# A change to a kernel

A Trainium2 kernel in Tile for eight cores. Each change is traced through the code before it is run; then its result is given, and at the end why.

## The reference

~~~python
import jax, jax.numpy as jnp
from jax import lax
import numpy as np
D_MODEL = 1024
BATCH = 1
SEQ = 512
DEPTH = 2
CHUNK = 64
EXPAND = 2
D_INNER = EXPAND * D_MODEL
POOL_WINDOWS = (2, 4, 8, 16)
N_POOL_GROUPS = len(POOL_WINDOWS)
POOL_GROUP = D_INNER // N_POOL_GROUPS
HGRN_HEAD_DIM = 128
HGRN_HEADS = D_INNER // HGRN_HEAD_DIM
N_MIXERS = 2
N_POOL_LAYERS = (DEPTH + 1) // 2
N_HGRN_LAYERS = DEPTH // 2
EPS = 1e-6
kernel_name = "hybrid_pool_hgrn2_stream_encoder"
def rms_norm(x, g):
    xf = x.astype(jnp.float32)
    y = xf * lax.rsqrt(jnp.mean(xf * xf, axis=-1, keepdims=True) + EPS)
    return (y * g.astype(jnp.float32)).astype(x.dtype)
def multiscale_pool(v):
    T = v.shape[1]
    vf = v.astype(jnp.float32)
    cs = jnp.cumsum(vf, axis=1)
    pos = jnp.arange(T, dtype=jnp.float32)
    outs = []
    for g, w in enumerate(POOL_WINDOWS):
        lo, hi = g * POOL_GROUP, (g + 1) * POOL_GROUP
        c = cs[..., lo:hi]
        prev = jnp.pad(c[:, :-w], ((0, 0), (w, 0), (0, 0)))
        cnt = jnp.minimum(pos + 1.0, float(w))[None, :, None]
        outs.append((c - prev) / cnt - vf[..., lo:hi])
    return jnp.stack(outs, axis=2).astype(v.dtype)
def pool_mixer(h, w_in, w_grp, scale, w_out):
    B, T, _ = h.shape
    u = h @ w_in
    v, gate = jnp.split(u, 2, axis=-1)
    p = multiscale_pool(v)
    m = jnp.einsum('btgc,gcd->btgd', p, w_grp).reshape(B, T, D_INNER) * scale
    return (m * jax.nn.silu(gate)) @ w_out
def hgrn2_chunk_scan(q, k, v, b):
    _, Bn, H, C, dk = q.shape
    dv = v.shape[-1]
    causal = jnp.tril(jnp.ones((C, C), dtype=bool))
    def step(S, xs):
        qc, kc, vc, bc = xs
        diff = bc[:, :, :, None, :] - bc[:, :, None, :, :]
        diff = jnp.where(causal[None, None, :, :, None], diff, -jnp.inf)
        A = jnp.einsum('bhtd,bhsd,bhtsd->bhts', qc, kc, jnp.exp(diff))
        o = (jnp.einsum('bhts,bhsv->bhtv', A, vc)
             + jnp.einsum('bhtd,bhdv->bhtv', qc * jnp.exp(bc), S))
        b_last = bc[:, :, -1:, :]
        S = (jnp.exp(b_last[:, :, 0, :])[..., None] * S
             + jnp.einsum('bhsd,bhsv->bhdv', kc * jnp.exp(b_last - bc), vc))
        return S, o
    S0 = jnp.zeros((Bn, H, dk, dv), jnp.float32)
    _, o = lax.scan(step, S0, (q, k, v, b))
    return o
def hgrn2_mixer(h, w_in, lb, norm_g, w_out):
    B, T, _ = h.shape
    N = T // CHUNK
    u = h @ w_in
    q, fz, i, gate = jnp.split(u, 4, axis=-1)
    fz = fz.astype(jnp.float32)
    lbf = lb.astype(jnp.float32)
    log_f = jnp.logaddexp(jnp.log(lbf), jnp.log1p(-lbf) + jax.nn.log_sigmoid(fz))
    k = (1.0 - lbf) * jax.nn.sigmoid(-fz)
    def to_chunks(a):
        return a.astype(jnp.float32).reshape(B, N, CHUNK, HGRN_HEADS, HGRN_HEAD_DIM).transpose(1, 0, 3, 2, 4)
    qc, kc, vc, lfc = to_chunks(q), to_chunks(k), to_chunks(i), to_chunks(log_f)
    bc = jnp.cumsum(lfc, axis=3)
    o = hgrn2_chunk_scan(qc, kc, vc, bc)
    o = o.transpose(1, 0, 3, 2, 4).reshape(B, T, HGRN_HEADS, HGRN_HEAD_DIM)
    o = o * lax.rsqrt(jnp.mean(o * o, axis=-1, keepdims=True) + EPS)
    o = (o * norm_g.astype(jnp.float32).reshape(HGRN_HEADS, HGRN_HEAD_DIM)).reshape(B, T, D_INNER)
    o = o.astype(h.dtype)
    return (o * jax.nn.silu(gate)) @ w_out
def setup_float32(seed: int = 0) -> dict:
    key = jax.random.key(0)
    ks = jax.random.split(key, 12)
    f32 = jnp.float32
    x = jax.random.normal(ks[0], (BATCH, SEQ, D_MODEL), f32)
    norm_g = 1.0 + 0.05 * jax.random.normal(ks[1], (DEPTH, D_MODEL), f32)
    pool_w_in = jax.random.normal(ks[2], (N_POOL_LAYERS, D_MODEL, 2 * D_INNER), f32) * D_MODEL ** -0.5
    pool_w_grp = jax.random.normal(ks[3], (N_POOL_LAYERS, N_POOL_GROUPS, POOL_GROUP, POOL_GROUP), f32) * POOL_GROUP ** -0.5
    pool_scale = 1.0 + 0.1 * jax.random.normal(ks[4], (N_POOL_LAYERS, D_INNER), f32)
    pool_w_out = jax.random.normal(ks[5], (N_POOL_LAYERS, D_INNER, D_MODEL), f32) * D_INNER ** -0.5
    hgrn_w_in = jax.random.normal(ks[6], (N_HGRN_LAYERS, D_MODEL, 4 * D_INNER), f32) * D_MODEL ** -0.5
    hgrn_lower_bounds = 0.5 * jax.random.normal(ks[7], (DEPTH, D_INNER), f32)
    hgrn_norm_g = 1.0 + 0.05 * jax.random.normal(ks[8], (N_HGRN_LAYERS, D_INNER), f32)
    hgrn_w_out = jax.random.normal(ks[9], (N_HGRN_LAYERS, D_INNER, D_MODEL), f32) * D_INNER ** -0.5
    final_g = 1.0 + 0.05 * jax.random.normal(ks[10], (D_MODEL,), f32)
    return {"x": x, "norm_g": norm_g, "pool_w_in": pool_w_in, "pool_w_grp": pool_w_grp,
            "pool_scale": pool_scale, "pool_w_out": pool_w_out, "hgrn_w_in": hgrn_w_in,
            "hgrn_lower_bounds": hgrn_lower_bounds, "hgrn_norm_g": hgrn_norm_g,
            "hgrn_w_out": hgrn_w_out, "final_g": final_g}
def reference_float32(x, norm_g, pool_w_in, pool_w_grp, pool_scale, pool_w_out, hgrn_w_in,
              hgrn_lower_bounds, hgrn_norm_g, hgrn_w_out, final_g):
    p = jax.nn.softmax(hgrn_lower_bounds.astype(jnp.float32), axis=0)
    lbs = jnp.cumsum(p, axis=0) - p[0:1]
    h = x
    for layer in range(DEPTH):
        hn = rms_norm(h, norm_g[layer])
        j = layer // N_MIXERS
        if layer % N_MIXERS == 0:
            y = pool_mixer(hn, pool_w_in[j], pool_w_grp[j], pool_scale[j], pool_w_out[j])
        else:
            y = hgrn2_mixer(hn, hgrn_w_in[j], lbs[layer], hgrn_norm_g[j], hgrn_w_out[j])
        h = h + y.astype(h.dtype)
    return rms_norm(h, final_g)
_drawn_inputs = setup_float32
def setup_float32(seed=0):
    import zlib
    import numpy as np
    out = dict(_drawn_inputs(seed))
    spreads = {}
    factors = {}
    for name, (base, spread) in spreads.items():
        noise = np.random.default_rng([zlib.crc32(name.encode()), seed]).standard_normal(out[name].shape)
        drawn = base * np.exp(spread * noise) if base else spread * noise
        out[name] = __import__('jax').numpy.asarray(drawn.astype(out[name].dtype))
    for name, factor in factors.items():
        out[name] = (out[name] * factor).astype(out[name].dtype)
    return out
def setup_inputs():
    return {k: jnp.asarray(v).astype(jnp.bfloat16) for k, v in setup_float32(0).items()}
def reference(**inputs):
    out = reference_float32(**{k: v.astype(jnp.float32) for k, v in inputs.items()})
    return jax.tree.map(lambda v: v.astype(jnp.bfloat16), out)
~~~

## The kernel

This version passes the check below.

~~~python
import numpy as np
import ml_dtypes
import concourse.bass as bass
from concourse import mybir
from concourse.libnrt import PhysicalAddress, get_dma_mask_from_physical, logical_to_physical_core_id
A = mybir.ActivationFunctionType
O = mybir.AluOpType
F = mybir.dt.float32
B = mybir.dt.bfloat16
U8 = mybir.dt.uint8
EPS = 1e-6
GROUPS = [list(range(8))]
LB_FLOOR = 2.0 ** -15
def input_shard_spec():
    quad = ("core_a", "core_b")
    octo = ("core_a", "core_b", "hbm")
    return {
        "pool_w_grp": (None, quad, None, None),
        "pool_w_out": (None, quad, None),
        "pool_scale": (None, quad),
        "hgrn_lower_bounds": (None, octo),
        "hgrn_norm_g": (None, octo),
    }
def _pool_tables():
    tab = np.zeros((8, 128, 416), np.float32)
    for core in range(8):
        g, th = core // 2, core % 2
        w = 2 << g
        for t in range(2):
            for i in range(128):
                pos = t * 256 + th * 128 + i
                cnt = float(min(pos + 1, w))
                tab[core, i, 128 + i] = 1.0
                tab[core, i, t * 256 + i] -= 1.0
                for back in range(min(pos + 1, w)):
                    s = i - back
                    if s >= 0:
                        tab[core, s, t * 256 + i] += 1.0 / cnt
                    else:
                        tab[core, (0, 32 + th * 32)[t] + 32 + s, 384 + t * 16 + i] += 1.0 / cnt
    return (tab * 32.0).astype(ml_dtypes.bfloat16)
def _statics():
    st = np.zeros((128, 480), np.float32)
    pi = np.arange(128)
    st[:, 0:128] = np.eye(128)
    st[:, 128:256] = pi[:, None] % 32 == pi[None, :] % 32
    st[:, 256:384] = pi[:, None] <= pi[None, :]
    for r in range(8):
        for j in range(16):
            st[r * 16 + j, 384 + (r % 2) * 16 + j] = 1.0
    for t in range(2):
        for th in range(2):
            for j in range(16):
                st[(2 * t + th) * 16 + j, 416 + t * 32 + th * 16 + j] = 1.0
    return st.astype(ml_dtypes.bfloat16)
def kernel(tc, ins, outs):
    nc = tc.nc
    tab_d = nc.inline_tensor(_pool_tables(), name="pool_tab")
    st_d = nc.inline_tensor(_statics(), name="static_tab")
    with tc.sbuf_pool(name="w", bufs=1) as wp, tc.sbuf_pool(name="s", bufs=1) as sb, \
            tc.psum_pool(name="ps", bufs=8) as pp:
        with tc.manual_schedule():
            _body(tc, nc, ins, outs[0], tab_d, st_d, wp, sb, pp)
def _body(tc, nc, ins, out, tab_d, st_d, wp, sb, pp):
    sp, act, dve, pool, pe = nc.sync, nc.scalar, nc.vector, nc.gpsimd, nc.tensor
    def ps(dt=F):
        return pp.tile([128, 512 if dt == F else 1024], dt, name="ps", tag="ps")
    xt = [wp.tile([128, 1024], B, name=f"xt{t}") for t in range(2)]
    xh = wp.tile([128, 1024], B, name="xh")
    tab = wp.tile([128, 416], B, name="tab")
    rows = wp.tile([8, 128], B, name="rows")
    rows2 = wp.tile([10, 128], B, name="rows2")
    w_v = wp.tile([128, 8, 512], B, name="w_v", tag="w_v")
    w_g = wp.tile([128, 8, 512], B, name="w_g", tag="w_g")
    w_m = wp.tile([128, 4, 512], B, name="w_m", tag="w_m")
    w_o = wp.tile([128, 4, 1024], B, name="w_o")
    st = wp.tile([128, 480], B, name="st")
    xo = wp.tile([128, 1024], B, name="xo")
    g1q = wp.tile([128, 256], B, name="g1q")
    gfq = wp.tile([128, 256], B, name="gfq")
    w_h = wp.tile([128, 8, 1024], B, name="w_h")
    w_2 = wp.tile([128, 16, 1024], B, name="w_2")
    zeros = sb.tile([128, 512], B, name="zeros")
    xsum = sb.tile([128, 128], F, name="xsum")
    mask = sb.tile([128, 128], U8, name="mask")
    dve.memset(zeros[:], 0.0)
    pool.memset(xh[96:128, :], 0.0)
    wm = ins["pool_w_grp"][0, 0].rearrange("(k p) c -> p k c", p=128)
    act.dma_start(out=xh[0:96, :], in_=ins["x"][0].rearrange("(b r) c -> b r c", r=128)[0:3, 96:128, :])
    act.dma_start(out=w_m[:, 0:2, 0:256], in_=wm[:, 0:2, 0:256])
    pid = sp.partition_id()
    g_off = (pid // 2) * 512
    th_off = (pid % 2) * 128
    sp.dma_start(out=xt[0][:], in_=ins["x"][0, bass.ds(th_off, 128), :])
    sp.dma_start(out=tab[:], in_=tab_d[bass.ds(pid, 1), :, :].rearrange("o p f -> (o p) f"))
    sp.dma_start(out=xt[1][:], in_=ins["x"][0, bass.ds(th_off + 256, 128), :])
    act.dma_start(out=rows[:], in_=ins["norm_g"][0, :].rearrange("(k p) -> k p", p=128))
    wi = ins["pool_w_in"][0].rearrange("(k p) c -> p k c", p=128)
    for n in range(2):
        sp.dma_start(out=w_v[:, :, n * 256:n * 256 + 256], in_=wi[:, :, bass.ds(g_off + n * 256, 256)])
    for n in range(2):
        sp.dma_start(out=w_g[:, :, n * 256:n * 256 + 256], in_=wi[:, :, bass.ds(g_off + 2048 + n * 256, 256)])
    sp.dma_start(out=rows2[0:4, :], in_=ins["pool_scale"][0].rearrange("(k p) -> k p", p=128))
    sp.dma_start(out=rows2[4:8, :], in_=ins["hgrn_lower_bounds"].rearrange("l (h p) -> (l h) p", p=128))
    sp.dma_start(out=rows2[8:10, :], in_=ins["hgrn_norm_g"][0].rearrange("(h p) -> h p", p=128))
    sp.dma_start(out=w_m[:, 2:4, 0:256], in_=wm[:, 2:4, 0:256])
    sp.dma_start(out=w_m[:, :, 256:512], in_=wm[:, :, 256:512])
    wo = ins["pool_w_out"][0].rearrange("(k p) c -> p k c", p=128)
    for n in range(2):
        sp.dma_start(out=w_o[:, :, n * 512:n * 512 + 512], in_=wo[:, :, n * 512:n * 512 + 512])
    sp.dma_start(out=st[:], in_=st_d[:])
    sp.dma_start(out=xo[0:64, :], in_=ins["x"][0].rearrange("(T f) c -> T f c", T=4)[:, bass.ds(pid * 16, 16), :])
    for dst, src in ((g1q, ins["norm_g"][1]), (gfq, ins["final_g"])):
        sp.dma_start(out=dst[:], in_=src.rearrange("(q c) -> q c", q=4).unsqueeze(1).to_broadcast([4, 32, 256]))
    wh = ins["hgrn_w_in"][0].rearrange("(k p) c -> p k c", p=128)
    def load_wh(part):
        sp.dma_start(out=w_h[:, :, part * 256:part * 256 + 256],
                     in_=wh[:, :, bass.ds(pid * 256 + part * 2048, 256)])
    act.preload_act_table_set("abs_reciprocal_sqrt_and_small")
    nhalf = sb.tile([128, 8], F, name="nhalf")
    pool.memset(nhalf[:], -0.5)
    def warm(n):
        if n:
            p = ps()
            for _ in range(n):
                pe.matmul(p[:], zeros[:, 0:128], zeros[:], start=True, stop=True)
    mk = lambda nm, shape, dt: [sb.tile(shape, dt, name=f"{nm}_{u}") for u in range(2)]
    bcum = mk("bcum", [128, 2, 257], F)
    yp = mk("yp", [128, 1024], B)
    yr = [sb.tile([128, 512], B, name=f"yr{i}") for i in range(2)] + [sb.tile([128, 1024], B, name="yr2")]
    hT = mk("hT", [128, 2, 16, 8], B)
    HT = mk("HT", [128, 2, 8, 16, 8], B)
    zs = [mk(f"zs{t}", [128, 8, 32], B) for t in range(2)]
    zr = [mk(f"zr{t}", [128, 8, 32], B) for t in range(2)]
    osb = mk("osb", [128, 256], B)
    oall = mk("oall", [128, 2, 1024], B)
    dve.memset(oall[0][:], 0.0)
    pool.memset(oall[1][:], 0.0)
    pool.memset(xo[64:128, :], 0.0)
    shared = [x[:] for x in (*yr, *HT, *zr[0], *zr[1], *oall)]
    with tc.collective(replica_groups=GROUPS, shared_outs=shared, sems=11) as cc:
        sems = list(cc.sems)
        def exchange(dst, dst_ap, src_ap, **pat):
            s = sems.pop(0)
            inc = cc.remote_dma_broadcast_einops(dst_ap, src_ap, remote_sem=s, **pat)
            cc.wait_inc(s, inc, acquire=[dst[:]])
        ss = sb.tile([128, 3], F, name="ss")
        sp2 = sb.tile([128, 4], F, name="sp2")
        sph = sb.tile([96, 2], F, name="sph")
        junk = sb.tile([128, 1024], B, name="junk")
        junk2 = sb.tile([128, 1024], B, name="junk2")
        r0 = sb.tile([128, 3], F, name="r0")
        cst = sb.tile([128, 18], F, name="cst")
        rr = sb.tile([128, 544], B, name="rr")
        XT = [sb.tile([128, 8, 2, 128], B, name=f"XT_{u}", tag=f"big{u}") for u in range(2)]
        c0, c1 = slice(0, 512), slice(512, 1024)
        def sq_dve(dst, x, n, lo=0):
            dve.scalar_tensor_tensor(junk2[lo:lo + n, 0:x.shape[-1]], x, 1.0, x, O.mult, O.mult, accum_out=dst)
        def sq_act(dst, x, n, lo=0):
            act.activation(junk[lo:lo + n, 0:x.shape[-1]], x, A.Square, accum_out=dst)
        def r_inv(i, n=128):
            act.activation(r0[0:n, i:i + 1], ss[0:n, i:i + 1], A.Abs_reciprocal_sqrt)
        def ss_add(i, parts):
            n = parts.shape[0]
            dve.scalar_tensor_tensor(ss[0:n, i:i + 1], parts[:, 0:1], 1024 * EPS, parts[:, 1:2], O.add, O.add)
        sq_dve(sph[:, 0:1], xh[0:96, c0], 96)
        sq_act(sph[:, 1:2], xh[0:96, c1], 96)
        ss_add(0, sph)
        r_inv(0, 96)
        warm(11)
        pc = ps()
        pe.matmul(pc[:, 0:8], rows[:], tab[0:8, 128:136], start=True, stop=True)
        warm(1)
        sq_dve(sp2[:, 0:1], xt[0][:, c0], 128)
        sq_act(sp2[:, 1:2], xt[0][:, c1], 128)
        ss_add(1, sp2[:, 0:2])
        r_inv(1)
        dve.memset(rr[:, 512:544], 0.0)
        dve.tensor_scalar(rr[0:96, 512:544], tab[0:96, 384:416], r0[0:96, 0:1], None, O.mult)
        dve.tensor_scalar(rr[:, 0:256], tab[:, 0:256], r0[:, 1:2], None, O.mult)
        dve.tensor_scalar(cst[:, 0:8], pc[:, 0:8], 1.0 / 32, None, O.mult)
        sq_dve(sp2[:, 2:3], xt[1][:, c0], 128)
        sq_act(sp2[:, 3:4], xt[1][:, c1], 128)
        def rr1():
            dve.tensor_scalar(rr[:, 256:512], tab[:, 128:384], r0[:, 2:3], None, O.mult)
        for u in range(2):
            pool.memset(bcum[u][:, :, 0:1], 0.0)
        ones = sb.tile([128, 128], B, name="ones")
        pool.memset(ones[:], 1.0)
        epsc = sb.tile([128, 1], F, name="epsc")
        pool.memset(epsc[:], EPS)
        px = {}
        def transp(t):
            for kp in range(4):
                p = ps()
                for i in range(2):
                    k = 2 * kp + i
                    pe.matmul(p[:, i * 256:i * 256 + 256], xt[t][:, k * 128:k * 128 + 128],
                              rr[:, t * 256:t * 256 + 256], start=True, stop=True)
                    c = i * 256 + t * 128
                    pe.matmul(p[:, c:c + 16], xh[:, k * 128:k * 128 + 128],
                              rr[:, 512 + t * 16:528 + t * 16], start=False, stop=True, skip_group_check=True)
                    px[t, k] = p
                for i in range(2):
                    xt_evac(t, 2 * kp + i, 0, 128 if t == 0 else 256)
                if t == 0 and kp == 2:
                    ss_add(2, sp2[:, 2:4])
                    r_inv(2)
        def xt_evac(t, k, lo, hi):
            dst = XT[t][:, k].rearrange("p b c -> p (b c)")[:, lo:hi]
            o = k % 2 * 256
            if k // 2 % 2 == 1:
                dve.tensor_scalar(dst, px[t, k][:, o + lo:o + hi], cst[:, k:k + 1], None, O.mult)
            else:
                act.activation(dst, px[t, k][:, o + lo:o + hi], A.Copy, scale=cst[:, k:k + 1])
        pT = mk("pT", [128, 4, 128], B)
        sg = mk("sg", [128, 4, 128], B)
        z0 = mk("z0", [128, 4, 128], B)
        pv, pg = {}, {}
        def proj0(bank, w, t, x, mts, by_k=False):
            if t not in bank:
                bank[t] = ps()
            dst = {mt: (bank[t], mt * 128) for mt in mts}
            if by_k:
                bank[t, 0] = ps()
                dst[0] = (bank[t, 0], 0)
            for mt, k in ([(mt, k) for k in range(8) for mt in mts] if by_k else [(mt, k) for mt in mts for k in range(8)]):
                p, c = dst[mt]
                pe.matmul(p[:, c:c + 128], w[:, k, mt * 128:mt * 128 + 128], XT[t][:, k, x, :],
                          start=(k == 0), stop=(k == 7))
        def v0_evac(t):
            dst = pT[t][:].rearrange("p a b -> p (a b)")
            if (t, 0) in pv:
                dve.tensor_copy(dst[:, 0:128], pv[t, 0][:, 0:128])
                dve.tensor_copy(dst[:, 128:512], pv[t][:, 128:512])
            else:
                dve.tensor_copy(dst, pv[t][:])
        def g0_evac(t):
            act.activation(sg[t][:].rearrange("p a b -> p (a b)"), pg[t][:], A.Silu)
        def grp(t, mts=(0, 1, 2, 3), pm=None):
            pm = pm or ps()
            for mt in mts:
                for k in range(4):
                    pe.matmul(pm[:, mt * 128:mt * 128 + 128], w_m[:, k, mt * 128:mt * 128 + 128],
                              pT[t][:, k, :], start=(k == 0), stop=(k == 3))
            return pm
        def z0_mul(t, pm, mts=(0, 1, 2, 3)):
            for mt in mts:
                dve.scalar_tensor_tensor(z0[t][:, mt, :], pm[:, mt * 128:mt * 128 + 128], cst[:, 8 + mt:9 + mt],
                                         sg[t][:, mt, :], O.mult, O.mult)
        py0 = {}
        def y0(t, n, ks=(0, 1, 2, 3)):
            if ks[0] == 0:
                py0[t, n] = ps()
            for k in ks:
                pe.matmul(py0[t, n][:], z0[t][:, k, :], w_o[:, k, n * 512:n * 512 + 512],
                          start=(k == 0), stop=(k == 3))
        def y0_half(i):
            p = ps()
            c = 512 + i * 256
            for k in range(4):
                pe.matmul(p[:, 0:256], z0[0][:, k, :], w_o[:, k, c:c + 256], start=(k == 0), stop=(k == 3))
            if i == 0:
                dve.tensor_copy(yp[0][:, c:c + 256], p[:, 0:256])
            else:
                act.activation(yp[0][:, c:c + 256], p[:, 0:256], A.Copy)
        def y0_evac(t, n, eng):
            dst = yp[t][:, n * 512:n * 512 + 512]
            if eng is dve:
                dve.tensor_copy(dst, py0[t, n][:])
            else:
                act.activation(dst, py0[t, n][:], A.Copy)
        def y0_send(t, n=0):
            dst = yr[t * 2 + n]
            w = dst.shape[-1]
            exchange(dst, dst[:], yp[t][:, n * w:n * w + w], rearrange="R (S p) f -> S (R p) f")
        def yr_cols(t, q):
            return yr[q // 2][:, q % 2 * 256:q % 2 * 256 + 256] if t == 0 else yr[2][:, q * 256:q * 256 + 256]
        hn = sb.tile([128, 2, 256], B, name="hn")
        ss1 = sb.tile([128, 2], F, name="ss1")
        ms1 = sb.tile([128, 2], F, name="ms1")
        r1 = sb.tile([128, 2], F, name="r1")
        jk = sb.tile([128, 256], B, name="jk")
        ph, pn, pt = {}, {}, {}
        ident = st[:, 0:128]
        def n_x(t):
            ph[t] = ps()
            for q in range(4):
                pe.matmul(ph[t][q * 32:q * 32 + 32, 0:256], st[:, 416 + t * 32:448 + t * 32],
                          xo[:, q * 256:q * 256 + 256], start=True, stop=False, tile_position=(0, q * 32))
        def n_sum(t):
            for q in range(4):
                pe.matmul(ph[t][q * 32:q * 32 + 32, 0:256], st[:, 384:416], yr_cols(t, q),
                          start=False, stop=True, tile_position=(0, q * 32))
        def n_sq(t):
            act.activation(jk[:], ph[t][:, 0:256], A.Square, accum_out=ss1[:, t:t + 1])
        def n_r(t):
            pn[t] = ps()
            pe.matmul(pn[t][:, 0:1], xsum[:], ss1[:, t:t + 1], start=True, stop=True)
            dve.tensor_scalar(ms1[:, t:t + 1], pn[t][:, 0:1], 1.0 / 1024, EPS, O.mult, O.add)
            pool.tensor_tensor(r1[:, t:t + 1], ms1[:, t:t + 1], nhalf[:, 0:1], O.pow)
        def rsq(dst, src):
            act.activation(dst, src, A.Ln, scale=1.0 / 1024, bias=epsc[:])
            act.activation(dst, dst, A.Exp, scale=-0.5)
        def n_rx(t):
            pn[t] = ps()
            pe.matmul(pn[t][:, 0:1], xsum[:], ss1[:, t:t + 1], start=True, stop=True)
            rsq(r1[:, t:t + 1], pn[t][:, 0:1])
        def n_hn(t):
            dve.scalar_tensor_tensor(hn[:, t, :], ph[t][:, 0:256], r1[:, t:t + 1], g1q[:], O.mult, O.mult)
        def n_tr(t):
            for c in range(2):
                p = pt[t, c] = ps(B)
                pe.transpose(p[:, 0:128], hn[:, t, c * 128:c * 128 + 128], ident)
        def n_send(t):
            dst = hT[t][:].rearrange("p a j (q c) -> p c q (a j)", c=2)
            for c in range(2):
                srcp = pt[t, c][:, 0:128].rearrange("p (q f) -> p q f", q=4)
                if t == 1:
                    dve.tensor_copy(dst[:, c], srcp)
                else:
                    act.activation(dst[:, c], srcp, A.Copy)
            exchange(HT[t], HT[t][:].rearrange("p a r j k -> p a r (j k)"),
                     hT[t][:].rearrange("p a j k -> p a (j k)"), repeat="R p a f -> S p a R f")
        ldiff = sb.tile([128, 2], F, name="ldiff")
        ltan = sb.tile([128, 2], F, name="ltan")
        lbv = sb.tile([128, 2], F, name="lbv")
        om = sb.tile([128, 2], F, name="om")
        lnom = sb.tile([128, 2], F, name="lnom")
        nlnom = sb.tile([128, 2], F, name="nlnom")
        ngf = sb.tile([128, 2], F, name="ngf")
        transp(0)
        proj0(pv, w_v, 0, 0, (0, 1), True)
        rr1()
        for k in range(8):
            xt_evac(0, k, 128, 256)
        transp(1)
        proj0(pv, w_v, 0, 0, (2, 3))
        v0_evac(0)
        proj0(pg, w_g, 0, 1, (0, 1))
        act.preload_act_table_set("silu_and_others")
        proj0(pv, w_v, 1, 1, (0,))
        pc2 = ps()
        pe.matmul(pc2[:, 0:10], rows2[:], tab[0:10, 128:138], start=True, stop=True)
        dve.tensor_scalar(cst[:, 8:18], pc2[:, 0:10], 1.0 / 32, None, O.mult)
        pool.tensor_tensor(ldiff[:], cst[:, 14:16], cst[:, 12:14], O.subtract)
        act.activation(ltan[:], ldiff[:], A.Tanh, scale=0.5)
        pool.tensor_scalar(lbv[:], ltan[:], 0.5, 0.5, O.mult, O.add)
        pool.tensor_scalar(lbv[:], lbv[:], LB_FLOOR, None, O.max)
        pool.tensor_scalar(om[:], ltan[:], -0.5, 0.5, O.mult, O.add)
        pool.tensor_scalar(om[:], om[:], LB_FLOOR, None, O.max)
        proj0(pg, w_g, 0, 1, (2, 3))
        g0_evac(0)
        pm0 = grp(0, (0, 1))
        z0_mul(0, pm0, (0, 1))
        pm0 = grp(0, (2, 3))
        z0_mul(0, pm0, (2, 3))
        proj0(pv, w_v, 1, 1, (1,))
        y0(0, 0)
        y0_evac(0, 0, dve)
        y0_send(0, 0)
        proj0(pv, w_v, 1, 1, (2,))
        y0_half(0)
        y0_half(1)
        y0_send(0, 1)
        dve.tensor_copy(w_h[:, 0, 0:257:256], yp[0][:, 767:1024:256])
        load_wh(1)
        load_wh(0)
        proj0(pv, w_v, 1, 1, (3,))
        v0_evac(1)
        n_x(0)
        n_x(1)
        dve.tensor_copy(xsum[:], st[:, 128:256])
        pool.tensor_copy(mask[:], st[:, 256:384])
        proj0(pg, w_g, 1, 0, (0,))
        n_sum(0)
        n_sq(0)
        proj0(pg, w_g, 1, 0, (1,))
        n_r(0)
        n_hn(0)
        proj0(pg, w_g, 1, 0, (2, 3))
        g0_evac(1)
        pm1 = grp(1, (0, 1))
        n_tr(0)
        n_send(0)
        pm2 = grp(1, (2, 3))
        act.preload_act_table_set("natural_log_exp_and_others")
        act.activation(lnom[:], om[:], A.Ln)
        z0_mul(1, pm1, (0, 1))
        z0_mul(1, pm2, (2, 3))
        dve.tensor_copy(w_h[:, 0, 512:513], hT[0][:, 1, 15, 7:8])
        load_wh(2)
        y0(1, 0, (0, 1))
        y0(1, 0, (2, 3))
        y0_evac(1, 0, dve)
        y0(1, 1)
        y0_evac(1, 1, act)
        y0_send(1)
        dve.tensor_copy(w_h[:, 0, 768:769], yp[1][:, 1023:1024])
        load_wh(3)
        dve.tensor_scalar(nlnom[:], lnom[:], -1.0, None, O.mult)
        w2 = ins["hgrn_w_out"][0].rearrange("(k p) c -> p k c", p=128)
        def load_w2(gate, ks):
            dve.tensor_copy(w_2[:, ks[0]:ks[-1] + 2:2, 0:1].rearrange("p a b -> p (a b)"), gate)
            for k in ks:
                sp.dma_start(out=w_2[:, k:k + 2, :], in_=w2[:, k:k + 2, :])
        Hm = [HT[t][:].rearrange("p a r j k -> p k a (r j)") for t in range(2)]
        ra = wp.tile([128, 8, 512], B, name="ra", tag="w_v")
        rb = wp.tile([128, 8, 512], B, name="rb", tag="w_g")
        rc = wp.tile([128, 4, 512], B, name="rc", tag="w_m")
        q1, k1, qi, ki = ([ra[:, 2 * i], ra[:, 2 * i + 1]] for i in range(4))
        eq, AL, sgm, gcl = ([rb[:, 2 * i], rb[:, 2 * i + 1]] for i in range(4))
        vv, ALl = ([rc[:, 2 * i], rc[:, 2 * i + 1]] for i in range(2))
        fcl = mk("fcl", [128, 512], F)
        eL = [sb.tile([128, 2, 512], F, name=f"eL_{u}", tag=f"big{u}") for u in range(2)]
        ee = [x[:, 0] for x in eL]
        Ls = [x[:, 1] for x in eL]
        Ms = mk("Ms", [128, 512], F)
        fd = mk("fd", [128, 164], F)
        fc = mk("fc", [128, 164], F)
        QL = {hs: mk(f"QL{hs}", [128, 256 // hs, hs], B) for hs in (64, 32, 16)}
        KL = {hs: mk(f"KL{hs}", [128, 256 // hs, hs], B) for hs in (64, 32, 16)}
        kT = mk("kT", [128, 512], B)
        U0 = sb.tile([128, 2, 128], B, name="U0")
        S2 = sb.tile([128, 2, 128], B, name="S2")
        S3 = sb.tile([128, 2, 128], B, name="S3")
        sqo = mk("sqo", [128, 512], B)
        zo, rz = eq, AL
        pq, pv1, pg1, po_, pss, pal, pu_, pk_ = ({} for _ in range(8))
        hc = lambda h: slice(h * 256, h * 256 + 256)
        ac = lambda a: slice(a * 128, a * 128 + 128)
        def proj_f(t, h, ks=range(8), p=None):
            p = p or ps()
            for k in ks:
                pe.matmul(p[:, 0:256], w_h[:, k, 256 + h * 128:384 + h * 128], Hm[t][:, k],
                          start=(k == 0), stop=(k == 7))
            return p
        def clamp(t, h, p):
            dve.tensor_scalar(fcl[t][:, hc(h)], p[:, 0:256], -60.0, lnom[:, h:h + 1], O.max, O.subtract)
        def elm_e(t, h):
            act.activation(ee[t][:, hc(h)], fcl[t][:, hc(h)], A.Exp, scale=-1.0, bias=nlnom[:, h:h + 1])
        def elm(t, h):
            elm_e(t, h)
            elm_l(t, h)
        def elm_l(t, h, which=(0, 1)):
            if 0 in which:
                act.activation(Ls[t][:, hc(h)], ee[t][:, hc(h)], A.Ln, bias=1.0)
            if 1 in which:
                act.activation(Ms[t][:, hc(h)], ee[t][:, hc(h)], A.Ln, scale=lbv[:, h:h + 1], bias=1.0)
        def wsum(t, h):
            pool.tensor_tensor(fcl[t][:, hc(h)], fcl[t][:, hc(h)], Ls[t][:, hc(h)], O.add)
        def proj_q(t, h, ks=range(8)):
            if h == 0 and ks[0] == 0:
                pq[t] = ps()
            for k in ks:
                pe.matmul(pq[t][:, hc(h)], w_h[:, k, h * 128:128 + h * 128], Hm[t][:, k],
                          start=(k == 0), stop=(k == 7))
        def proj_g(t, h, ks=range(8)):
            if ks[0] == 0:
                pg1[t, h] = ps()
            c = hc(0)
            for k in ks:
                pe.matmul(pg1[t, h][:, c], w_h[:, k, 768 + h * 128:896 + h * 128], Hm[t][:, k],
                          start=(k == 0), stop=(k == 7))
        def proj_v(t, th, ks=range(8)):
            if ks[0] == 0 and (th == 0 or t == 1):
                pv1.setdefault(t, []).append(ps())
            c = hc(th if t == 0 else 0)
            for k in ks:
                pe.matmul(pv1[t][-1][:, c], Hm[t][:, k, th], w_h[:, k, 512:768], start=(k == 0), stop=(k == 7))
        def v_evac(t, th=None):
            c = slice(0, 512) if th is None else hc(th)
            src = pv1[t][th or 0][:, 0:c.stop - c.start]
            act.activation(vv[t][:, c], src, A.Copy)
        def hcs(hs):
            return slice(hs[0] * 256, hs[-1] * 256 + 256)
        def g_clamp(t, hs=(0, 1)):
            for h in hs:
                dve.tensor_scalar(gcl[t][:, hc(h)], pg1[t, h][:, hc(0)], -60.0, None, O.max)
        def g_exp(t, hs=(0, 1)):
            act.activation(ee[t][:, hcs(hs)], gcl[t][:, hcs(hs)], A.Exp, scale=-1.0)
        def g_sig(t, step, hs=(0, 1)):
            if step == 0:
                act.activation(ee[t][:, hcs(hs)], ee[t][:, hcs(hs)], A.Ln, bias=1.0)
            else:
                act.activation(sgm[t][:, hcs(hs)], ee[t][:, hcs(hs)], A.Exp, scale=-1.0)
        def g_div(t, hs=(0, 1)):
            pool.tensor_tensor(sgm[t][:, hcs(hs)], gcl[t][:, hcs(hs)], sgm[t][:, hcs(hs)], O.mult)
        bc = [x[:, :, 1:257] for x in bcum]
        def cum(t, h):
            dve.tensor_tensor_scan(bc[t][:, h], Ms[t][:, hc(h)], Ls[t][:, hc(h)], 0.0, O.add, O.subtract)
        def refsub(t, h):
            v = bc[t][:, h].rearrange("p (n e) -> p n e", e=16)
            dve.tensor_tensor(Ms[t][:, hc(h)].rearrange("p (n e) -> p n e", e=16), v,
                              v[:, :, 7].unsqueeze(2).to_broadcast([128, 16, 16]), O.subtract)
        def wadd(t, h):
            dve.tensor_tensor(fcl[t][:, hc(h)], fcl[t][:, hc(h)], Ms[t][:, hc(h)], O.add)
        def factors(t, eng, kinds):
            R = bc[t].rearrange("p h (n e) -> p h n e", e=16)[:, :, :, 7]
            bst = bcum[t][:, :, 0:256].rearrange("p h (t e) -> p h t e", e=128)[:, :, :, 0]
            ben = bc[t].rearrange("p h (t e) -> p h t e", e=128)[:, :, :, 127]
            for kind in kinds:
                if kind == 5:
                    eng.tensor_tensor(fd[t][:, 160:164].rearrange("p (h t) -> p h t", h=2), ben, bst, O.subtract)
                    continue
                if kind < 2:
                    ref, g = (bst, ben)[kind], 2
                else:
                    hs = 256 >> kind
                    ref, g = bc[t].rearrange("p h (i e) -> p h i e", e=2 * hs)[:, :, :, hs - 1], 128 // hs
                eng.tensor_tensor(fd[t][:, kind * 32:kind * 32 + 32].rearrange("p (h i n) -> p h i n", h=2, i=g),
                                  R.rearrange("p h (i n) -> p h i n", i=g),
                                  ref.unsqueeze(3).to_broadcast([128, 2, g, 16 // g]), O.subtract)
        def exps(t, h):
            exps_q(t, h)
            exps_k(t, h)
        def exps_q(t, h):
            act.activation(eq[t][:, hc(h)], Ms[t][:, hc(h)], A.Exp)
        def exps_k(t, h):
            act.activation(k1[t][:, hc(h)], fcl[t][:, hc(h)], A.Exp, scale=-1.0)
        def fexps(t):
            act.activation(fd[t][:], fd[t][:], A.Abs)
            act.activation(fc[t][:], fd[t][:], A.Exp, scale=-1.0)
        def dec(t, a):
            return fc[t][:, 160 + a:161 + a]
        def bcf(t, kind, i, lo, hi):
            f = fc[t][:, kind * 32:kind * 32 + 32].rearrange("p (i n) -> p i n", i=i)[:, :, lo:hi]
            return f.unsqueeze(3).to_broadcast([128, i, hi - lo, 16])
        def tok(x, i, lo, hi):
            return x.rearrange("p (i n e) -> p i n e", i=i, e=16)[:, :, lo:hi, :]
        def half(x, th):
            return x.rearrange("p (h t n e) -> p h t n e", h=2, t=2, e=16)[:, :, th]
        def fhalf(t, kind, th):
            f = fc[t][:, kind * 32:kind * 32 + 32].rearrange("p (h t n) -> p h t n", h=2, t=2)[:, :, th]
            return f.unsqueeze(3).to_broadcast([128, 2, 8, 16])
        def mul_q1(t):
            dve.tensor_tensor(q1[t], pq[t][:], eq[t], O.mult)
        def mul_ki(t, eng):
            if t == 0:
                eng.tensor_tensor(tok(ki[t], 1, 0, 32), tok(k1[t], 1, 0, 32), bcf(t, 1, 1, 0, 32), O.mult)
            else:
                eng.tensor_tensor(half(ki[t], 0), half(k1[t], 0), fhalf(t, 1, 0), O.mult)
        def mul_qi(t, eng):
            if t == 1:
                eng.tensor_tensor(tok(qi[t], 1, 0, 32), tok(q1[t], 1, 0, 32), bcf(t, 0, 1, 0, 32), O.mult)
            else:
                eng.tensor_tensor(half(qi[t], 1), half(q1[t], 1), fhalf(t, 0, 1), O.mult)
        def mul_ql(t, hss, eng=pool):
            for hs in hss:
                n, i = hs // 16, 256 // hs
                eng.tensor_tensor(QL[hs][t][:].rearrange("p i (n e) -> p i n e", e=16), tok(q1[t], i, n, 2 * n),
                                   bcf(t, {64: 2, 32: 3, 16: 4}[hs], i, n, 2 * n), O.mult)
        def mul_kl(t, hss, eng=dve):
            for hs in hss:
                n, i = hs // 16, 256 // hs
                eng.tensor_tensor(KL[hs][t][:].rearrange("p i (n e) -> p i n e", e=16), tok(k1[t], i, 0, n),
                                  bcf(t, {64: 2, 32: 3, 16: 4}[hs], i, 0, n), O.mult)
        def kt(t):
            pk = ps(B)
            aa = (0, 1, 2, 3) if t == 0 else (0, 2)
            for i, a in enumerate(aa):
                pe.transpose(pk[:, ac(i)], ki[t][:, ac(a)], ident)
            pk_[t] = pk
        def kt_evac(t):
            n = (512, 256)[t]
            act.activation(kT[t][:, 0:n], pk_[t][:, 0:n], A.Copy)
        def leaf(t):
            pl = ps()
            for a in range(4):
                pe.matmul(pl[:, ac(a)], k1[t][:, ac(a)], q1[t][:, ac(a)], start=True, stop=True)
            pal[t] = pl
        def al_evac(t):
            pl = pal[t]
            dve.copy_predicated(ALl[t].rearrange("p (a b) -> p a b", a=4),
                                mask[:].unsqueeze(1).to_broadcast([128, 4, 128]),
                                pl[:].rearrange("p (a b) -> p a b", a=4))
        def offd(t):
            po = pal[t]
            for hs in (64, 32, 16):
                for i in range(256 // hs):
                    s0 = (i * 2 * hs) % 128
                    c0 = i * 2 * hs + hs
                    pe.matmul(po[s0:s0 + hs, c0:c0 + hs], KL[hs][t][:, i, :], QL[hs][t][:, i, :],
                              start=True, stop=True, skip_group_check=True)
        def vt(t, h, th):
            return vv[t][:, th * 256 + h * 128:th * 256 + h * 128 + 128]
        def state0():
            pu_[0] = ps()
            for a in range(4):
                pe.matmul(pu_[0][:, ac(a)], kT[0][:, ac(a)], vt(0, a // 2, a % 2), start=True, stop=True)
        def state0_evac():
            act.activation(U0[:], pu_[0][:].rearrange("p (h t c) -> p h t c", h=2, t=2)[:, :, 0], A.Copy)
        def state0_s2():
            for h in range(2):
                dve.scalar_tensor_tensor(S2[:, h, :], U0[:, h, :], dec(0, 2 * h + 1), pu_[0][:, ac(2 * h + 1)],
                                         O.mult, O.add)
        def state1():
            pu = ps()
            for h in range(2):
                pe.matmul(pu[:, ac(h)], kT[1][:, ac(h)], vt(1, h, 0), start=True, stop=True)
            return pu
        def state1_s3(pu):
            for h in range(2):
                dve.scalar_tensor_tensor(S3[:, h, :], S2[:, h, :], dec(1, 2 * h), pu[:, ac(h)], O.mult, O.add)
        def o_mm(t, aa=(0, 2, 1, 3)):
            if aa[0] == 0:
                po_[t] = ps()
            p = po_[t]
            for a in aa:
                h, th = a // 2, a % 2
                T = 2 * t + th
                pe.matmul(p[:, ac(a)], vt(t, h, th), ALl[t][:, ac(a)], start=True, stop=(T == 0))
                if T > 0:
                    state = (None, U0, S2, S3)[T][:, h, :]
                    pe.matmul(p[:, ac(a)], state, qi[t][:, ac(a)], start=False, stop=True)
        def o_sq(t, hs=(0, 1)):
            c = slice(hs[0] * 256, hs[-1] * 256 + 256)
            act.activation(sqo[t][:, c], po_[t][:, c], A.Square)
        def o_g(t, hs=(0, 1), g=None):
            g = g or sgm
            for h in hs:
                dve.scalar_tensor_tensor(zo[t][:, hc(h)], po_[t][:, hc(h)], cst[:, 16 + h:17 + h], g[t][:, hc(h)],
                                         O.mult, O.mult)
        def o_gate(t, hs):
            dve.tensor_tensor(zo[t][:, hcs(hs)], zo[t][:, hcs(hs)], rz[t][:, hcs(hs)], O.mult)
        def o_ss(t, hs=(0, 1)):
            c = slice(hs[0] * 256, hs[-1] * 256 + 256)
            pss[t] = ps()
            pe.matmul(pss[t][:, c], ones[:], sqo[t][:, c], start=True, stop=True)
        def o_r(t, step, hs=(0, 1)):
            c = slice(hs[0] * 256, hs[-1] * 256 + 256)
            if step == 0:
                act.activation(Ms[t][:, c], pss[t][:, c], A.Ln, scale=1.0 / 128, bias=epsc[:])
            else:
                act.activation(rz[t][:, c], Ms[t][:, c], A.Exp, scale=-0.5)
        rs = sb.tile([128, 4], F, name="rs")
        dg = sb.tile([128, 256], B, name="dg")
        prz = {}
        def o_ss1(h):
            pss[1 + h] = ps()
            if h == 0:
                pe.matmul(pss[1][:, 0:256], ones[:], sqo[1][:, hc(0)], start=True, stop=True)
            else:
                for a in range(2):
                    pe.matmul(pss[2][:, a:a + 1], sqo[1][:, ac(2 + a)], ones[:, 0:1], start=True, stop=True)
        def o_r1(step):
            if step == 0:
                act.activation(rs[:, 0:2], pss[2][:, 0:2], A.Ln, scale=1.0 / 128, bias=epsc[:])
            else:
                act.activation(rs[:, 2:4], rs[:, 0:2], A.Exp, scale=-0.5)
        def o_diag():
            for a in range(2):
                dve.tensor_scalar(dg[:, ac(a)], ident, rs[:, 2 + a:3 + a], None, O.mult)
        def o_spread():
            prz[1] = ps()
            pe.matmul(prz[1][:, 0:256], ones[:], dg[:], start=True, stop=True)
        def o_gate1():
            dve.tensor_tensor(zo[1][:, hc(1)], zo[1][:, hc(1)], prz[1][:, 0:256], O.mult)
        def o_send(t, h):
            v = lambda x: x[:, hc(h)].rearrange("p (a s j) -> p a s j", a=2, s=8)
            dst = zs[t][h][:].rearrange("p s (a j) -> p a s j", a=2)
            dve.tensor_tensor(dst, v(zo[t]), v((rz, sgm)[t][t]), O.mult)
            exchange(zr[t][h], zr[t][h][:], zs[t][h][:], rearrange="R p S f -> S p R f")
        ss3 = sb.tile([128, 2], F, name="ss3")
        r3 = sb.tile([128, 2], F, name="r3")
        yg = mk("yg", [128, 256], B)
        ssb = sb.tile([128, 2], B, name="ssb")
        py = ph
        def yproj(t, h, rs=range(8)):
            for r in rs:
                for q in range(4):
                    pe.matmul(py[t][q * 32:q * 32 + 32, 0:256], zr[t][h][:, r, :],
                              w_2[:, r * 2 + h, q * 256:q * 256 + 256],
                              start=False, stop=True, tile_position=(0, q * 32), skip_group_check=True)
        def final_a(t):
            act.activation(jk[:], py[t][:, 0:256], A.Square, accum_out=ss3[:, t:t + 1])
            if t == 0:
                dve.tensor_copy(ssb[:, 0:1], ss3[:, 0:1])
                dve.tensor_tensor(ssb[:, 1:2], ss3[:, 0:1], ssb[:, 0:1], O.subtract)
        def final_b(t):
            p2 = ps()
            if t == 0:
                for i in range(2):
                    pe.matmul(p2[:, 0:1], st[:, 128:256], ssb[:, i:i + 1], start=(i == 0), stop=(i == 1))
            else:
                pe.matmul(p2[:, 0:1], xsum[:], ss3[:, t:t + 1], start=True, stop=True)
            dve.tensor_tensor(yg[t][:], py[t][:, 0:256], gfq[:], O.mult)
            act.activation(r3[:, t:t + 1], p2[:, 0:1], A.Abs_reciprocal_sqrt, scale=1.0 / 1024, bias=epsc[:])
            dve.tensor_scalar(osb[t][:], yg[t][:], r3[:, t:t + 1], None, O.mult)
        def gather():
            for arm in tc.SwitchCoreId([mybir.EngineType.Pool], n=128):
                rank = arm.logical % 8
                phys = [logical_to_physical_core_id(arm.logical - rank + r, arm.node_id_4) for r in range(8)]
                to = PhysicalAddress.from_phys(phys[0])
                masks = [get_dma_mask_from_physical(p, phys[0]) for p in phys]
                eng = [e for e in range(16) if masks[rank] >> e & 1]
                for t in range(2):
                    moves = []
                    for i in range(8):
                        q, th = i // 2, i % 2
                        dst = oall[t][rank * 16:rank * 16 + 16, th, q * 256:q * 256 + 256]
                        moves.append(bass.RemoteDMATransfer(
                            dma_engine_mask=sum(1 << e for e in eng[i::8]), srcs=[osb[t][i * 16:i * 16 + 16, :]],
                            dsts=[bass.Dst(dst, rid=to.rid, pnc=to.pnc, write_sem=sems[t].sem)]))
                    cc.remote_dma_fused(moves)
                    if rank == 0:
                        cc.wait_inc(sems[t], sum(m.bit_count() for m in masks), acquire=[oall[t][:]])
        def store(t):
            for th in range(2):
                r0w = t * 256 + th * 128
                (sp if th == 0 else act).dma_start(out=out[0, r0w:r0w + 128, :], in_=oall[t][:, th, :])
        pool.memset(ALl[0], 0.0)
        pool.memset(ALl[1], 0.0)
        p0 = [None, None]
        p1 = [None, None]
        p0[0] = proj_f(0, 0)
        clamp(0, 0, p0[0])
        p0[1] = proj_f(0, 1)
        elm_e(0, 0)
        proj_q(0, 0, (0, 1))
        n_sum(1)
        load_w2(yr[2][:, 0:1], (0,))
        elm_l(0, 0, (0,))
        n_sq(1)
        elm_l(0, 0, (1,))
        clamp(0, 1, p0[1])
        wsum(0, 0)
        proj_q(0, 0, (2, 3, 4, 5))
        n_rx(1)
        elm_e(0, 1)
        proj_q(0, 0, (6, 7))
        cum(0, 0)
        n_hn(1)
        elm_l(0, 1)
        refsub(0, 0)
        wsum(0, 1)
        proj_q(0, 1)
        n_tr(1)
        n_send(1)
        load_w2(hT[1][:, 0, 0, 0:7], (2, 4, 6, 8, 10, 12, 14))
        wadd(0, 0)
        exps(0, 0)
        proj_v(0, 0)
        proj_v(0, 1)
        cum(0, 1)
        factors(0, pool, (1, 2, 3, 4, 0, 5))
        refsub(0, 1)
        wadd(0, 1)
        exps(0, 1)
        fexps(0)
        proj_g(0, 0)
        mul_q1(0)
        mul_ql(0, (64, 32, 16))
        mul_ki(0, dve)
        mul_kl(0, (64,))
        mul_qi(0, pool)
        v_evac(0)
        p1[0] = proj_f(1, 0)
        clamp(1, 0, p1[0])
        mul_kl(0, (32,))
        p1[1] = proj_f(1, 1)
        elm(1, 0)
        clamp(1, 1, p1[1])
        mul_kl(0, (16,))
        elm(1, 1)
        kt(0)
        leaf(0)
        kt_evac(0)
        wsum(1, 0)
        g_clamp(0, (0,))
        cum(1, 0)
        proj_g(0, 1)
        offd(0)
        g_clamp(0, (1,))
        refsub(1, 0)
        wsum(1, 1)
        cum(1, 1)
        exps_q(1, 0)
        g_exp(0, (0,))
        proj_q(1, 0)
        wadd(1, 0)
        refsub(1, 1)
        factors(1, pool, (2, 3, 4, 1))
        factors(1, dve, (0, 5))
        exps_k(1, 0)
        state0()
        exps_q(1, 1)
        wadd(1, 1)
        al_evac(0)
        proj_q(1, 1)
        act.activation(fd[1][:], fd[1][:], A.Abs)
        exps_k(1, 1)
        act.activation(fc[1][:], fd[1][:], A.Exp, scale=-1.0)
        state0_evac()
        g_exp(0, (1,))
        g_sig(0, 0)
        mul_q1(1)
        proj_v(1, 0)
        proj_v(1, 1, (0, 1, 2, 3))
        o_mm(0)
        mul_ki(1, pool)
        mul_kl(1, (64, 32, 16))
        mul_ql(1, (64, 32))
        mul_ql(1, (16,), dve)
        mul_qi(1, pool)
        v_evac(1, 0)
        kt(1)
        leaf(1)
        kt_evac(1)
        o_sq(0)
        g_sig(0, 1)
        proj_v(1, 1, (4, 5, 6, 7))
        v_evac(1, 1)
        pu1 = state1()
        state0_s2()
        offd(1)
        state1_s3(pu1)
        al_evac(1)
        o_ss(0)
        o_r(0, 0)
        g_div(0, (0,))
        g_div(0, (1,))
        o_r(0, 1)
        o_g(0, (0,))
        o_g(0, (1,))
        proj_g(1, 0, (0, 1, 2, 3, 4))
        o_mm(1, (0, 2, 1, 3))
        o_sq(1, (0,))
        o_sq(1, (1,))
        proj_g(1, 0, (5, 6, 7))
        o_send(0, 0)
        g_clamp(1, (0,))
        o_send(0, 1)
        proj_g(1, 1, (0, 1))
        o_ss1(0)
        proj_g(1, 1, (2, 3))
        o_ss1(1)
        proj_g(1, 1, (4, 5, 6, 7))
        o_r(1, 0, (0,))
        g_exp(1, (0,))
        o_r1(0)
        o_r(1, 1, (0,))
        g_sig(1, 0, (0,))
        o_r1(1)
        g_sig(1, 1, (0,))
        o_g(1, (0,), gcl)
        g_clamp(1, (1,))
        g_exp(1, (1,))
        g_sig(1, 0, (1,))
        o_gate(1, (0,))
        o_diag()
        o_send(1, 0)
        o_g(1, (1,), gcl)
        g_sig(1, 1, (1,))
        yproj(0, 0)
        yproj(0, 1, (0, 1, 2, 3))
        o_spread()
        yproj(0, 1, (4, 5, 6, 7))
        o_gate1()
        o_send(1, 1)
        final_a(0)
        act.preload_act_table_set("abs_reciprocal_sqrt_and_small")
        yproj(1, 0)
        final_b(0)
        yproj(1, 1)
        final_a(1)
        final_b(1)
        gather()
        store(0)
        store(1)
~~~

## The check

Each version is built for the chip and then run in the instruction-level simulator with its race detector on. The run must end, and the outputs must be finite and agree with the reference within bounds. A version can fail by a data race, a semaphore race, a deadlock, NaN or inf, wrong values, a read of memory that it has not written, or a refusal by the build. The simulator fills memory that was never written with NaN and refuses most reads of bytes that still belong to an earlier tile. Tile gives a tile its slot at its first write; tiles of one tag take their slots in the order in which the code first writes them, while other ready work may be reordered; a deadlock over slots is found when the kernel is built.

## Change 1, to the kernel above

~~~diff
--- before.py
+++ after.py
@@ -75,7 +75,7 @@
     w_m = wp.tile([128, 4, 512], B, name="w_m", tag="w_m")
     w_o = wp.tile([128, 4, 1024], B, name="w_o")
     st = wp.tile([128, 480], B, name="st")
-    xo = wp.tile([128, 1024], B, name="xo")
+    xo = wp.tile([128, 2, 256], B, name="xo")
     g1q = wp.tile([128, 256], B, name="g1q")
     gfq = wp.tile([128, 256], B, name="gfq")
     w_h = wp.tile([128, 8, 1024], B, name="w_h")
@@ -109,7 +109,11 @@
     for n in range(2):
         sp.dma_start(out=w_o[:, :, n * 512:n * 512 + 512], in_=wo[:, :, n * 512:n * 512 + 512])
     sp.dma_start(out=st[:], in_=st_d[:])
-    sp.dma_start(out=xo[0:64, :], in_=ins["x"][0].rearrange("(T f) c -> T f c", T=4)[:, bass.ds(pid * 16, 16), :])
+    xq = ins["x"][0].rearrange("(t h f) c -> h f t c", t=2, h=2)[:, bass.ds(pid * 16, 16), :, :]
+    for q in range(4):
+        for h in range(2):
+            p0 = q * 32 + h * 16
+            sp.dma_start(out=xo[p0:p0 + 16, :, :], in_=xq[h, :, :, q * 256:q * 256 + 256])
     for dst, src in ((g1q, ins["norm_g"][1]), (gfq, ins["final_g"])):
         sp.dma_start(out=dst[:], in_=src.rearrange("(q c) -> q c", q=4).unsqueeze(1).to_broadcast([4, 32, 256]))
     wh = ins["hgrn_w_in"][0].rearrange("(k p) c -> p k c", p=128)
@@ -129,16 +133,15 @@
     yp = mk("yp", [128, 1024], B)
     yr = [sb.tile([128, 512], B, name=f"yr{i}") for i in range(2)] + [sb.tile([128, 1024], B, name="yr2")]
     hT = mk("hT", [128, 2, 16, 8], B)
-    HT = mk("HT", [128, 2, 8, 16, 8], B)
+    HT = [mk(f"HT{t}", [128, 8, 16, 8], B) for t in range(2)]
     zs = [mk(f"zs{t}", [128, 8, 32], B) for t in range(2)]
     zr = [mk(f"zr{t}", [128, 8, 32], B) for t in range(2)]
     osb = mk("osb", [128, 256], B)
     oall = mk("oall", [128, 2, 1024], B)
     dve.memset(oall[0][:], 0.0)
     pool.memset(oall[1][:], 0.0)
-    pool.memset(xo[64:128, :], 0.0)
-    shared = [x[:] for x in (*yr, *HT, *zr[0], *zr[1], *oall)]
-    with tc.collective(replica_groups=GROUPS, shared_outs=shared, sems=11) as cc:
+    shared = [x[:] for x in (*yr, *HT[0], *HT[1], *zr[0], *zr[1], *oall)]
+    with tc.collective(replica_groups=GROUPS, shared_outs=shared, sems=13) as cc:
         sems = list(cc.sems)
         def exchange(dst, dst_ap, src_ap, **pat):
             s = sems.pop(0)
@@ -285,13 +288,11 @@
         ident = st[:, 0:128]
         def n_x(t):
             ph[t] = ps()
-            for q in range(4):
-                pe.matmul(ph[t][q * 32:q * 32 + 32, 0:256], st[:, 416 + t * 32:448 + t * 32],
-                          xo[:, q * 256:q * 256 + 256], start=True, stop=False, tile_position=(0, q * 32))
+            dve.tensor_copy(ph[t][:, 0:256], xo[:, t, :])
         def n_sum(t):
             for q in range(4):
                 pe.matmul(ph[t][q * 32:q * 32 + 32, 0:256], st[:, 384:416], yr_cols(t, q),
-                          start=False, stop=True, tile_position=(0, q * 32))
+                          start=False, stop=True, tile_position=(0, q * 32), skip_group_check=True)
         def n_sq(t):
             act.activation(jk[:], ph[t][:, 0:256], A.Square, accum_out=ss1[:, t:t + 1])
         def n_r(t):
@@ -320,8 +321,9 @@
                     dve.tensor_copy(dst[:, c], srcp)
                 else:
                     act.activation(dst[:, c], srcp, A.Copy)
-            exchange(HT[t], HT[t][:].rearrange("p a r j k -> p a r (j k)"),
-                     hT[t][:].rearrange("p a j k -> p a (j k)"), repeat="R p a f -> S p a R f")
+            for th in range(2):
+                exchange(HT[t][th], HT[t][th][:].rearrange("p r j k -> p r (j k)"),
+                         hT[t][:, th].rearrange("p j k -> p (j k)"), repeat="R p f -> S p R f")
         ldiff = sb.tile([128, 2], F, name="ldiff")
         ltan = sb.tile([128, 2], F, name="ltan")
         lbv = sb.tile([128, 2], F, name="lbv")
@@ -404,7 +406,12 @@
             dve.tensor_copy(w_2[:, ks[0]:ks[-1] + 2:2, 0:1].rearrange("p a b -> p (a b)"), gate)
             for k in ks:
                 sp.dma_start(out=w_2[:, k:k + 2, :], in_=w2[:, k:k + 2, :])
-        Hm = [HT[t][:].rearrange("p a r j k -> p k a (r j)") for t in range(2)]
+        Hm = [[HT[t][th][:].rearrange("p r j k -> p k (r j)") for th in range(2)] for t in range(2)]
+        def proj(p, c0, w0, t, ks):
+            for i in (i for k in ks for i in (2 * k, 2 * k + 1)):
+                th, k = i // 8, i % 8
+                pe.matmul(p[:, c0 + th * 128:c0 + th * 128 + 128], w_h[:, k, w0:w0 + 128], Hm[t][th][:, k],
+                          start=(k == 0), stop=(k == 7))
         ra = wp.tile([128, 8, 512], B, name="ra", tag="w_v")
         rb = wp.tile([128, 8, 512], B, name="rb", tag="w_g")
         rc = wp.tile([128, 4, 512], B, name="rc", tag="w_m")
@@ -431,9 +438,7 @@
         ac = lambda a: slice(a * 128, a * 128 + 128)
         def proj_f(t, h, ks=range(8), p=None):
             p = p or ps()
-            for k in ks:
-                pe.matmul(p[:, 0:256], w_h[:, k, 256 + h * 128:384 + h * 128], Hm[t][:, k],
-                          start=(k == 0), stop=(k == 7))
+            proj(p, 0, 256 + h * 128, t, ks)
             return p
         def clamp(t, h, p):
             dve.tensor_scalar(fcl[t][:, hc(h)], p[:, 0:256], -60.0, lnom[:, h:h + 1], O.max, O.subtract)
@@ -452,22 +457,17 @@
         def proj_q(t, h, ks=range(8)):
             if h == 0 and ks[0] == 0:
                 pq[t] = ps()
-            for k in ks:
-                pe.matmul(pq[t][:, hc(h)], w_h[:, k, h * 128:128 + h * 128], Hm[t][:, k],
-                          start=(k == 0), stop=(k == 7))
+            proj(pq[t], h * 256, h * 128, t, ks)
         def proj_g(t, h, ks=range(8)):
             if ks[0] == 0:
                 pg1[t, h] = ps()
-            c = hc(0)
-            for k in ks:
-                pe.matmul(pg1[t, h][:, c], w_h[:, k, 768 + h * 128:896 + h * 128], Hm[t][:, k],
-                          start=(k == 0), stop=(k == 7))
+            proj(pg1[t, h], 0, 768 + h * 128, t, ks)
         def proj_v(t, th, ks=range(8)):
             if ks[0] == 0 and (th == 0 or t == 1):
                 pv1.setdefault(t, []).append(ps())
             c = hc(th if t == 0 else 0)
             for k in ks:
-                pe.matmul(pv1[t][-1][:, c], Hm[t][:, k, th], w_h[:, k, 512:768], start=(k == 0), stop=(k == 7))
+                pe.matmul(pv1[t][-1][:, c], Hm[t][th][:, k], w_h[:, k, 512:768], start=(k == 0), stop=(k == 7))
         def v_evac(t, th=None):
             c = slice(0, 512) if th is None else hc(th)
             src = pv1[t][th or 0][:, 0:c.stop - c.start]
~~~

### Trace

1. The diff, hunk by hunk.
   - `xo` goes from [128,1024] to [128,2,256].
   - The single load of `xo[0:64]` becomes eight loads of 16 partitions each, from a view `xq`.
   - `HT` becomes four tiles [128,8,16,8]. The memset of `xo[64:128]` is dropped. `shared` lists the new tiles, and `sems` goes from 11 to 13.
   - `n_x` replaces four `start=True` matmuls into `ph[t]` with a VectorE `tensor_copy` from `xo[:, t, :]`. `n_sum` keeps `start=False` and adds `skip_group_check=True`.
   - `n_send` makes two exchanges, one per `th`.
   - `Hm` becomes nested, and a helper `proj` issues 128-column matmuls. `proj_f`, `proj_q`, `proj_g` and `proj_v` use these.

2. `xo` loads. `"(t h f) c -> h f t c"` with t=2, h=2 gives f=128, so `xq` is [2,16,2,1024] after the slice, and `xq[h, :, :, cols]` is [16,2,256], which matches `xo[p0:p0+16]`. For q=0,h=0 p0=0; for q=1,h=1 p0=48; for q=3,h=1 p0=112. The last load ends at 128, so all 128 partitions are written and the dropped memset leaves no hole. The old selection matrix sent row (2t+th)*16+j to output row th*16+j in quadrant q; the new placement q*32+h*16+j is the same. Layout is right.

3. Semaphores. Exchanges: `y0_send` three times, `n_send` 2 calls × 2 = 4, `o_send` four. That makes 11 pops of 13, leaving two for `sems[t]` in `gather`. Before, 3+2+4+2 = 11 agreed with the old constant. Each exchange has its own semaphore, so no two share a count.

4. `HT` shapes. The destination `"p r j k -> p r (j k)"` is [128,8,128]; the source `hT[t][:, th]` is [128,16,8], flattened to [128,128]; the repeat pattern `"R p f -> S p R f"` fits. Each wait acquires its own `HT[t][th]`, and the names `HT0_0` to `HT1_1` are distinct from `hT_0`. `Hm[t][th][:, k]` is [128,128]. Every byte of each tile comes from the eight ranks before a projection reads it.

5. `proj`. Does the split into two column halves open two accumulation groups in one bank? For `ks=(0,1)` i runs 0,1,2,3, giving th=0, k=0..3. For `(2,3,4,5)` i runs 4..11: th=0 k=4..7, then th=1 k=0..3. For `(6,7)` i runs 12..15. So th=0 ends before th=1 starts with k=0. The `start=True` of th=1 clears bits of the finished half but not its data. `proj_g(1, 0, (0,1,2,3,4))` stops at i=9 and resumes at 10, also in order. The values hold.

6. `n_x` and `n_sum`. The copy writes fp32 into `ph[t][:, 0:256]`, which is legal for VectorE, from an SBUF input that is fully loaded. `n_sum` then issues matmuls with `start=False` on the four quadrants. The Trainium skill's page on PSUM states that VectorE writes neither set nor clear the written bits, and that a matmul without `first_mm` adds where the bit is set and overwrites where it is clear. The question is which bits the bank holds in columns 0:256 when `n_sum` runs.

7. The tiles of tag `ps` in order of first write:
   - warm 0, `pc` 1, warm 2;
   - `transp(0)` 3 to 6;
   - `pv[0,0]` 7, `pv[0]` 8;
   - `transp(1)` 9 to 12;
   - `pg[0]` 13, `pv[1]` 14, `pc2` 15;
   - `grp` 16 and 17, `y0(0,0)` 18, `y0_half` 19 and 20;
   - `n_x(0)` 21, `n_x(1)` 22.
   
   With eight slots taken in rotation, 21 falls on slot 5, last held by 13 (`pg[0]`), and 22 falls on slot 6, last held by 14 (`pv[1]`).

8. Bits left by `pg[0]`. It runs mt=0, 1, 2, 3 in turn, each with `start=(k == 0)` into `c = mt*128`. The k=0 matmul of mt=3 clears the bits of the whole 2 KiB bank on all four quadrants (128 output rows), then sets columns 384:512 only. Nothing later in that tile is a matmul; `g0_evac` only reads. So columns 0:256 have clear bits. For `pv[1]`, mt=0,1,2,3 are issued in separate calls but in that order, so its bits are likewise set at 384:512 only.

9. Consequence. `n_sum(0)` meets clear bits in 0:256 on every quadrant, so the first matmul overwrites the seeded `xo` with the sum of `yr`, and then sets the bits. `n_sum(1)` does the same. The old `n_x` had set those bits through its `start=True` matmul; that block's service went with it. `skip_group_check=True` silences a check and changes no bit.

10. Would a different slot choice rescue it? Tiles 18, 19 and 20 leave bits set in 0:256 (512 or 256 columns in one start), so a seed there would be added to. Both `ph` tiles would need such a bank; in rotation neither gets one. No printed line sets bits in the `ph` banks between the copy and `n_sum`.

11. Effect. `ph[t]` then holds y of the first layer without the residual x. `n_sq` and `n_hn` normalise this wrong h, and because `py = ph`, `yproj` adds onto it and `final_a`/`final_b` produce the output from it. x has unit spread, so the loss is large, but every number stays finite. No unordered access appears: copy, matmul and reads are dependencies on one tile.

12. Weighing. The loads, exchanges, semaphore count and split projections close. The VectorE seed in a bank whose bits are clear is met on every schedule that rotates the slots, and ends as wrong finite values. The remaining doubt is which physical bank each `ph` tile gets. The forecast is disagreement with the reference.

Verdict before the run: it gives wrong values (chance of passing: 12 in 100).

### Result

The version gave wrong values.

~~~text
AssertionError: relative error 1.173196e+00 > 2e-2
assert 1.1731958539284049 < 0.02
~~~

## Trying a fix

Steps 8 and 9 found it: `n_sum` overwrites the seeded residual, which fits relative error 1.173196e+00 against 2e-2. A repair that keeps the VectorE seed must set the bits of columns 0:256 on all quadrants before the copy. A zero matmul in `n_x` does so for both tiles, whatever their banks.

~~~diff
--- before.py
+++ after.py
@@ -289,4 +289,5 @@
         def n_x(t):
             ph[t] = ps()
+            pe.matmul(ph[t][:, 0:256], zeros[:, 0:128], zeros[:, 0:256], start=True, stop=True)
             dve.tensor_copy(ph[t][:, 0:256], xo[:, t, :])
         def n_sum(t):
~~~

The new matmul writes 128 partitions by 256 columns, so every bit that `n_sum` and `yproj` meet is set. The copy then replaces the zeros without touching the bits, and both later sums add onto x. No tile or semaphore is added. Matmul, copy and sum overlap in one tile, so they are ordered. The remaining risk is a second numerical fault hidden in the split exchanges or projections, whose indices close by hand. Chance of passing: 91 in 100.

The patched version passed the check.

The run confirms that the matmul before the copy cures the fault: both sums now add onto x (the patched version was not run on a chip). It keeps the new `xo` loads and the VectorE seed. It gives up a seed without TensorE: `n_x` needs one matmul per `t`, and the copy waits for it. The run does not show which banks the `ph` tiles had. The printed lines show no second place to mend.

## Why change 1 failed

The Trainium skill's PSUM page has the rule that decides the case: only TensorE instructions change the written bits, and on trn2 the one seed value that is safe under a VectorE write, whatever the bits, is 0. Before the change the four `start=True` matmuls in `n_x` placed x and set the bits of columns 0:256 in the same instructions, so the bank's history did not matter. The bits are chip behaviour measured on trn2, so a chip with clear bits would lose the residual too (not run).

The trace in hindsight. The forecast was right, and steps 6 to 9 decided it. Recounts agree: 23 first writes of `ps` up to tile 22, 21 and 13 on slot 5, 22 and 14 on slot 6, and 11 pops plus two kept of 13 semaphores. The slot rotation in step 7 is an assumption about the allocator; the results fit it but do not print the banks.

The patched version keeps the eight `xo` loads, the split `HT`, the per-`th` exchanges and `proj`, and its outputs agree with the reference. So steps 2 to 5 closed rightly as far as the check goes. As the patch adds only the `start=True` matmul before the copy, the pass also bears out what steps 8 and 9 rest on: bits in columns 0:256 were clear when `n_sum` ran, at least in part of them in one of the two `ph` banks.

To carry over. When a `start=True` matmul that seeds a PSUM accumulation is replaced by a VectorE or ScalarE write, work out which written bits the bank's previous matmuls left in those columns, since on trn2 a nonzero seed is overwritten wherever they are clear.
